# A change to a kernel

A Trainium2 kernel in Tile. Each change is traced through the code before it is run; then its result is given, and at the end why.

## The inputs

From the reference program:

~~~python
D_MODEL = 1024
BATCH = 1
SEQ = 2048
DEPTH = 1
DEC_BATCH = 1
DEC_SEQ = 32
PAST_LEN = 128
CHUNK = 64
WINDOW = 128
WINDOW_CHUNKS = WINDOW // CHUNK
N_HEADS = 8
N_KV_HEADS = 2
HEAD_DIM = 64
GROUP = N_HEADS // N_KV_HEADS
ATTN_DIM = N_HEADS * HEAD_DIM
KV_DIM = N_KV_HEADS * HEAD_DIM
CONV_DIM = 512
CONV_WIDTH = 3
PLE_DIM = 256
ROPE_THETA = 10000.0
EPS = 1e-6
NEG = -1e30
SPLIT_SIZES = (ATTN_DIM, KV_DIM, KV_DIM, ATTN_DIM, CONV_DIM, CONV_DIM, CONV_DIM, CONV_DIM, D_MODEL, D_MODEL)
IN_DIM = 2 * ATTN_DIM + 2 * KV_DIM + 4 * CONV_DIM + 2 * D_MODEL
kernel_name = "hybrid_swa_sink_shortconv_stream_step"
_drawn_inputs = setup_inputs
def setup_inputs(seed: int = 0) -> dict:
    key = jax.random.key(seed)
    ks = jax.random.split(key, 20)
    f32 = jnp.float32
    L = min(WINDOW, PAST_LEN)
    nrm = lambda k_, shape, s: jax.random.normal(k_, shape, f32) * s
    return {
        "x_prompt": nrm(ks[0], (BATCH, SEQ, D_MODEL), 1.0),
        "x_sample": nrm(ks[1], (DEC_BATCH, DEC_SEQ, D_MODEL), 1.0),
        "p_prompt": nrm(ks[2], (DEPTH, BATCH, SEQ, PLE_DIM), 1.0),
        "p_sample": nrm(ks[3], (DEPTH, DEC_BATCH, DEC_SEQ, PLE_DIM), 1.0),
        "cache_k": nrm(ks[4], (DEPTH, DEC_BATCH, L, N_KV_HEADS, HEAD_DIM), 1.0),
        "cache_v": nrm(ks[5], (DEPTH, DEC_BATCH, L, N_KV_HEADS, HEAD_DIM), 1.0),
        "state_conv": nrm(ks[6], (DEPTH, DEC_BATCH, CONV_WIDTH - 1, CONV_DIM), 1.0),
        "ln_g": 1.0 + nrm(ks[7], (DEPTH, D_MODEL), 0.05),
        "w_in": nrm(ks[8], (DEPTH, D_MODEL, IN_DIM), D_MODEL ** -0.5),
        "q_norm_g": 1.0 + nrm(ks[9], (DEPTH, HEAD_DIM), 0.05),
        "k_norm_g": 1.0 + nrm(ks[10], (DEPTH, HEAD_DIM), 0.05),
        "sink": nrm(ks[11], (DEPTH, N_HEADS), 0.5),
        "conv_w": nrm(ks[12], (DEPTH, CONV_WIDTH, CONV_DIM), CONV_WIDTH ** -0.5),
        "w_attn_out": nrm(ks[13], (DEPTH, ATTN_DIM, D_MODEL), ATTN_DIM ** -0.5),
        "w_conv_out": nrm(ks[14], (DEPTH, CONV_DIM, D_MODEL), CONV_DIM ** -0.5),
        "w_o": nrm(ks[15], (DEPTH, D_MODEL, D_MODEL), D_MODEL ** -0.5),
        "w_ple_gate": nrm(ks[16], (DEPTH, D_MODEL, D_MODEL), D_MODEL ** -0.5),
        "w_ple_proj": nrm(ks[17], (DEPTH, PLE_DIM, D_MODEL), PLE_DIM ** -0.5),
    }
def setup_inputs(seed=0):
    import zlib
    import numpy as np
    out = dict(_drawn_inputs(seed))
    spreads = {}
    factors = {'q_norm_g': 8.0, 'sink': 64.0}
    for name, (base, spread) in spreads.items():
        noise = np.random.default_rng([zlib.crc32(name.encode()), seed]).standard_normal(out[name].shape)
        drawn = base * np.exp(spread * noise) if base else spread * noise
        out[name] = __import__('jax').numpy.asarray(drawn.astype(out[name].dtype))
    for name, factor in factors.items():
        out[name] = (out[name] * factor).astype(out[name].dtype)
    return out
~~~

## The kernel

This version passes the check below. Parts that the changes do not touch are left out, as marked.

~~~python
from contextlib import ExitStack
import concourse.bass as bass
import concourse.tile as tile
from concourse import mybir
from concourse._compat import with_exitstack
F32 = mybir.dt.float32
F32R = mybir.dt.float32r
AF = mybir.ActivationFunctionType
ALU = mybir.AluOpType
AX = mybir.AxisListType
P = 128
D = 1024
TP = 2048
TS = 32
TT = TP + TS
KT = 8
HALVES = [(0, 512), (1024, 528)]
QM = 528
BLOCKS = [(0, 512), (512, 512), (1024, 528), (1552, 528)]
# ... lines 20 to 26 stand in the diff
AHEAD = 2
KP = 41
FIRST = 6
SECOND = 4
EPS = 1e-6
SCALE = 0.125
UQ, UGA, UC, UM, UY, UO, UPG, UPP = 0, 6, 10, 26, 42, 50, 58, 66
@with_exitstack
def tile_hybrid_stream_step(ctx: ExitStack, tc: tile.TileContext, x, xT, pT, wu, consts, rope, ckT, cv_dup,
                            ck_raw, cv_raw, yT, kpo, vpo, cpo, kso, vso, cso):
    nc = tc.nc
    add, sub, mul = ALU.add, ALU.subtract, ALU.mult
    const = ctx.enter_context(tc.tile_pool(name="const", bufs=1))
    wp = ctx.enter_context(tc.tile_pool(name="wp", bufs=WB))
    tp = ctx.enter_context(tc.tile_pool(name="tp", bufs=14))
    dram = ctx.enter_context(tc.tile_pool(name="dram", bufs=1, space=bass.MemoryType.DRAM))
    psp = ctx.enter_context(tc.tile_pool(name="psp", bufs=8, space=bass.MemoryType.PSUM))
# ... lines 44 to 46 left out
        return psp.tile([P, 512], F32, tag="ps", name=name)
    def tmp(name, dt=F32, cols=W):
        return tp.tile([P, cols], dt, tag="t", name=name)
    def scratch(name, cols=TT):
        return dram.tile([P, cols], F32, tag=name, name=name)
# ... lines 52 to 66 left out
    now, fin, seq, events = [0.0], [0.0], [0], []
    busy = {"V": 0.0, "S": 0.0, "G": 0.0, "Y": 0.0}
    live = {"ps": 0, "P": 0, "ph": 0, "qs": 0, "q": 0, "r": 0, "z": 0, "ga": 0, "tmp": 0, "wf": 0, "k": 0, "kx": 0, "v": 0}
    limit = {"ps": 8, "P": 2, "ph": 1, "qs": 1, "q": 1, "r": 1, "z": 1, "ga": 2, "tmp": 14, "wf": 8, "k": KP, "kx": 20, "v": NV // 2 - 1}
# ... lines 71 to 78 left out
    def cost(key, op, kw):
        if op == "dma_start":
            return 0.9 if kw.get("accum_op") is not None else 0.57 if key == "G" else 0.42
        n = size(kw["out"])
        if key == "T":
            return max(0.109, 0.00044 * n + 0.0064)
        if key == "S":
            return 0.2 + 0.00082 * n + (0.13 if kw.get("accum_out") is not None else 0.0)
        if key == "G":
            return 2.03 if kw.get("op") == ALU.pow else 0.35 + 0.0021 * n
# ... lines 89 to 91 left out
    class Engine:
        def __init__(self, key, engine):
            self.key, self.engine = key, engine
        def __getattr__(self, op):
            f = getattr(self.engine, op)
            def call(**kw):
                us = cost(self.key, op, kw)
                if self.key == "T":
                    now[0] += us
                    end = now[0]
                else:
                    busy[self.key] = end = max(busy[self.key], now[0]) + us
                if op == "dma_start":
                    if wire[0] is None:
                        end += 6.6 if kw.get("accum_op") is not None else 5.2
# ... lines 107 to 109 left out
                fin[0] = max(fin[0], end)
                return f(**kw)
            return call
    eV, eS, eG, eT, eY = [Engine(*x) for x in (("V", nc.vector), ("S", nc.scalar), ("G", nc.gpsimd), ("T", nc.tensor),
                                           ("Y", nc.sync))]
    def at(us, fn, need=None, rank=0):
        events.append((us, rank, seq[0], fn, need or {}))
# ... lines 117 to 120 left out
    def fits(need):
        return all(busy[n] <= now[0] + 0.35 if t == "@" else live[t] + n + (max(banks[0], floor[0]) if t == "ps" else 0) <= limit[t]
# ... lines 123 to 127 left out
    def go(g, us=None, need=None, rank=0):
        def step():
            fin[0] = now[0]
            try:
                need = next(g)
            except StopIteration:
                return
            if need is None:
                at(fin[0] - 0.1, step, None, rank)
            else:
                at(fin[0] + SEM, step, need, rank)
        at(now[0] if us is None else us, step, need, rank)
    def due():
        while True:
            for e in sorted((e for e in events if e[0] <= now[0]), key=order[0]):
                if fits(e[4]):
                    break
# ... lines 145 to 150 left out
    def idle(us=0.1):
        now[0] += us
        due()
    def restart():
        assert not events
        now[0], banks[0], wire[0] = 0.0, 0, None
        for x in (busy, live):
# ... lines 158 to 160 left out
    z_q = dram.tile([P, 6, TT], F32, tag="z_q", name="z_q")
    z_ga = dram.tile([P, 4, TT], F32, tag="z_ga", name="z_ga")
    z_at = dram.tile([P, 4, TT], F32, tag="z_at", name="z_at")
# ... lines 164 to 167 left out
    def split(hi, lo, src):
        nc.scalar.copy(out=hi, in_=src)
        nc.vector.tensor_tensor(out=lo, in0=src, in1=hi.bitcast(F32), op=sub)
    def split_half(hi, lo, src):
        nc.scalar.activation(out=hi, in_=src, func=AF.Copy, scale=0.5)
        nc.vector.scalar_tensor_tensor(out=lo, in0=src, scalar=0.5, in1=hi.bitcast(F32), op0=mul, op1=sub)
# ... lines 174 to 178 left out
    G = len(groups)
# ... lines 180 to 182 left out
    steps.append([(0, 0, 6)])
# ... lines 184 to 212 left out
    for i in range(G):
        steps += [[(0, i, 7)], [(0, i, 5)]]
        steps += [[(0, i + 1, 6)]] if i + 1 < G else [[seconds.pop(0)] for _ in range(2)]
        steps += [[(0, i, 3)], [(0, i, 4)]]
        while begun <= i + AHEAD and begun < G:
            steps += [[(0, begun, p)] for p in ((1,) if begun < FIRST + SECOND else (1, 2))]
            begun += 1
# ... lines 220 to 240 stand in the diff
    for s in steps:
        for s_ in s:
            key = ("s", *s_) if len(s_) == 3 else ("l", *s_[1:3], tile_of(s_[1], s_[3]))
            if key not in worder:
# ... lines 245 to 251 stand in the diff
    WS = {7: 0, 5: 1, 6: 2, 3: 3}
    raw_of, made, used = {}, [], [0]
    raws = [0]
    ahead, raws_ahead = [4], [2]
    def quad(name):
        return wp.tile([P, 4, P], F32, tag="wf", name=name, bufs=8)
    def load_quad(u, s, name):
        t = quad(name)
        nc.sync.dma_start(out=t, in_=wu[u, :, 4 * s:4 * s + 4, :])
        return t
    sums = {}
    def make_sums(g):
        _, _, u1, u2 = groups[g]
        a11, a21, a22, a12 = [load_quad(u, s, f"a{g}_{i}") for i, (u, s) in
                              enumerate(((u1, 0), (u2, 0), (u2, 1), (u1, 1)))]
        sc = quad(f"sc{g}")
        nc.vector.tensor_tensor(out=sc, in0=a11, in1=a21, op=add)
        nc.vector.tensor_tensor(out=a21, in0=a21, in1=a22, op=add)
        nc.vector.tensor_tensor(out=a11, in0=a11, in1=a21, op=add)
        nc.vector.tensor_tensor(out=a12, in0=a12, in1=a11, op=add)
# ... lines 272 to 288 stand in the diff
        if key[0] == "pp":
            return UPP + key[2] // 2, key[2] % 2
        if key[0] == "B" and key[4] not in WS:
            u = key[2] + key[3]
            return {1: (u, 0), 2: (u, 1), 4: (u + 4, 1)}[key[4]]
        return None
    def load_w(i):
        key = worder[i]
        if key[0] == "q":
            return load_quad(key[2], key[3], f"wr{i}")
        if key[0] == "pp":
# ... lines 300 to 302 left out
        _, h, g, p = key
        _, _, u1, u2 = groups[g]
        if p in (1, 2):
            return load_quad(u1, p - 1, f"wr{i}")
        if h == 0:
            if g not in sums:
                make_sums(g)
            return sums[g].pop(p)
# ... lines 311 to 313 left out
        nc.sync.dma_start(out=t, in_=wsum[g][:, WS[p]])
        return t
    quads_of = {}
    def load_second(g, p, name):
# ... lines 318 to 320 left out
        nc.sync.dma_start(out=t, in_=wsum[g][:, WS[3]])
        return t
    def load_set(gs, p, t, i):
# ... lines 324 to 326 left out
        elif len(gs) == 1:
            d[1] = quad(f"wr{i}")
            nc.gpsimd.tensor_tensor(out=d[1][:, 0:2], in0=d[0][:, 0::2], in1=d[0][:, 1::2], op=add)
        elif t == 1:
# ... lines 331 to 333 left out
            for o, v, w in ((d[1][:, 0:2], a[:, 0::2], b[:, 0::2]), (b[:, 0::2], b[:, 0::2], b[:, 1::2]),
                            (d[1][:, 2:4], a[:, 0::2], b[:, 0::2]), (d[3], a[:, 1::2], d[1][:, 2:4])):
                (nc.vector if p == 2 else nc.gpsimd).tensor_tensor(out=o, in0=v, in1=w, op=add)
            del d[0]
        return d[t] if t == 0 else d.pop(t)
    gone = [0]
    def prefetch(upto):
        upto = min(upto, len(worder))
        while len(made) < upto:
            i = len(made)
            while raws[0] < min(i + raws_ahead[0], len(worder)):
                raw_of[raws[0]] = load_w(raws[0])
                raws[0] += 1
            w = wp.tile([P, 2, 4, P], F32R, tag="w", name=f"w{i}")
            n = 2 if worder[i][0] == "l" and worder[i][3] == (3 if len(worder[i][1]) == 2 else 1) else 4
            split(w[:, 0, :n], w[:, 1, :n], raw_of.pop(i)[:, :n])
            made.append(w)
    def next_w(key):
        i = used[0]
        assert worder[i] == key, (worder[i], key)
        used[0] += 1
        prefetch(gone[0] + ahead[0])
        return made[i]
# ... lines 357 to 360 left out
    def row(name, dt=F32):
        return kp.tile([P, QM], dt, tag="k", name=name)
    def xrow(name, dt=F32):
        return xp.tile([P, QM], dt, tag="x", name=name)
    def pair(name, of=row):
        return of(f"{name}_h", F32R), of(f"{name}_l", F32R)
    def x_split(h, p, k, q, src):
        X[p, k] = pair(f"x{h}_{p}_{k}", xrow if p in (3, 4) or (p == 5 and (k >= 2 or h)) else row)
        split(X[p, k][0][:, :q], X[p, k][1][:, :q], src[:, :q])
    def rms_rows(name, q, mean):
        tiles = [(o, min(P, q - o)) for o in range(0, q, P)]
# ... lines 372 to 381 left out
        for i, (o, n) in enumerate(tiles):
            nc.tensor.transpose(out=rps[o // 512][:, o % 512:o % 512 + n], in_=dg[:n, i], identity=ident[:n, :n])
        nc.scalar.copy(out=rb[:, :min(q, 512)], in_=rps[0][:, :min(q, 512)])
        if q > 512:
            nc.scalar.copy(out=rb[:, 512:q], in_=rps[1][:, :q - 512])
        return rb
    def mean_of_tokens(name, t0):
        def mean(tiles, rs):
# ... lines 390 to 392 left out
            for i, (o, n) in enumerate(tiles):
# ... lines 394 to 397 left out
            nc.vector.scalar_tensor_tensor(out=rs[:, :m], in0=ms[:, 0, :m], scalar=EPS, in1=ms[:, 1, :m],
                                           op0=add, op1=add)
# ... lines 400 to 408 left out
    B, T = {}, {}
# ... lines 410 to 498 left out
    def consume(h, g, r, j, t, pss):
        kind, n, _, _ = groups[g]
# ... lines 501 to 597 left out
        ps = s.pop(b) if q in "BDC" else s[b]
# ... lines 599 to 629 left out
        elif groups[gs[0]][0] in ("Cu", "Bg"):
# ... lines 631 to 637 left out
    def run(todo):
# ... lines 639 to 645 left out
        for key in todo:
# ... lines 647 to 653 left out
        for (h, g, _), pss in zip(todo, banks):
# ... lines 655 to 657 left out
            def copy(name):
                t = tmp(f"{name}{h}_{g}")
                for ps, (c0, cn) in zip(pss, subs):
                    nc.scalar.copy(out=t[:, c0:c0 + cn], in_=ps[:, :cn])
                return t
# ... lines 663 to 715 left out
    def hilo0(h, lo, src, key, after=None):
        yield {"@": "S"}
        eS.copy(out=h, in_=src)
# ... lines 719 to 726 left out
        eY.dma_start(out=t[:, :512], in_=pT[k * P:(k + 1) * P, 512 * b:512 * b + 512])
# ... lines 728 to 732 left out
        eY.dma_start(out=raw, in_=wu[UPP + h // 2, :, 4 * (h % 2):4 * (h % 2) + 4, :])
# ... lines 734 to 737 left out
        eY.dma_start(out=cst, in_=consts)
# ... lines 739 to 742 left out
        eY.dma_start(out=v[:, :q0], in_=xT[k * P:(k + 1) * P, j * q0:(j + 1) * q0])
# ... lines 744 to 761 left out
        tiles = [(o, P) for o in range(0, q0, P)]
# ... lines 763 to 782 left out
        eS.copy(out=rb[:, :q0], in_=rps[:, :q0])
# ... lines 784 to 811 left out
        T[k] = xrow(f"T1_{k}")
# ... lines 813 to 831 left out
    def sums0():
# ... lines 833 to 837 left out
        sc = quad("sc0")
# ... lines 839 to 850 left out
        _, h, g, p = worder[i]
        t = quad(f"wr{i}")
        eY.dma_start(out=t, in_=wu[groups[g][2], :, 4 * (p - 1):4 * p, :])
# ... lines 854 to 864 left out
        eS.copy(out=w[:, 0], in_=src)
# ... lines 866 to 885 left out
    def wait0(keys, ps=0):
        n = 0
        while not all(k in have0 for k in keys) or live["ps"] + ps > 8:
# ... lines 889 to 895 left out
    def product0(bn):
        b, n = bn
        live["ps"] += 1
        ps = bank(f"pp{b}_{n}")
        for k in range(2):
            c = (2 * (n % 2) + k) * P
            w = [x[:, c:c + P] for x in wpp[n // 2]]
            for e, (a, r) in enumerate(((0, 0), (0, 1), (1, 0))):
# ... lines 904 to 909 left out
        go(evict0(b, n, ps), now[0] + SEM, {"tmp": 1, "@": "S"}, -1)
    def evict0(b, n, ps):
        t = tmp(f"pp{b}_{n}")
# ... lines 913 to 918 left out
    def step0(todo):
        p = todo[0][2]
        pss = []
        for key in todo:
# ... lines 923 to 927 left out
            pss.append(s["b" if p == 2 else "a"][0])
        i0 = used[0]
        used[0] += len(todo)
        for k in range(4):
            wait0([(p, k)])
            x = X[p, k]
            for j, ps in enumerate(pss):
                wait0([("w", i0 + j)])
                w = made[i0 + j]
                for e, (a, r) in enumerate(((0, 0), (0, 1), (1, 0))):
# ... lines 938 to 940 left out
        for j, key in enumerate(todo):
            free("w")
            early = p == 2 and key[1] >= FIRST
            go(after0(key, pss[j]), now[0] + SEM,
               {"k" if early else "tmp": 1, "@": "S"} if early or p in (1, 6) else {"@": "V"}, -1)
    def after0(key, ps):
        h, g, p = key
        s = st[h, g]
        if p in (1, 6):
            t = s["s1" if p == 1 else "u2"] = tmp(f"s{p}_{g}")
            eS.copy(out=t[:, :q0], in_=ps[:, :q0])
            return
        if g >= FIRST:
            s["s2"] = row(f"s2_0_{g}")
            eS.copy(out=s["s2"][:, :q0], in_=ps[:, :q0])
# ... lines 956 to 959 left out
        t = s.pop("s1")
        eV.tensor_tensor(out=t[:, :q0], in0=ps[:, :q0], in1=t[:, :q0], op=add)
# ... lines 962 to 964 left out
        kind, n = groups[g][:2]
        if kind == "z":
            eG.dma_start(out=z_q[:, n, :q0], in_=t[:, :q0])
        elif kind == "ga":
# ... lines 969 to 972 left out
            eV.scalar_tensor_tensor(out=th[:, :q0], in0=th[:, :q0], scalar=1.0, in1=t[:, :q0], op0=add, op1=mul)
# ... lines 974 to 984 left out
    with tc.manual_schedule():
        warm = row("warm")
# ... lines 987 to 990 left out
        now[0] = 0.9
        free("k")
        due()
        while fill and fill[0][0][0] == 0:
            wait0(fill[0][1])
            if fill and fill[0][0][0] == 0:
                product0(fill.pop(0)[0])
        for todo in steps[:NS - 1]:
            step0(todo)
        while fill:
            wait0(fill[0][1])
            if fill:
                product0(fill.pop(0)[0])
        step0(steps[NS - 1])
        while events or todo_loads:
            idle()
            if not (set(live) - {"w", "tmp", "ps", "k"} and events) and not todo_loads and not events:
                break
    raws[0] = len(made)
    ahead[0] = WB
    gone[0] = used[0]
    at_step = {x: i for i, todo in enumerate(steps) for x in todo}
    refills = {}
    pairs_ = [gs for gs in sets if len(gs) == 2]
    for p, at_ in ((2, (0, G - 1, 2)), (1, (1, pairs_[1], 2, "E")), (6, (1, pairs_[3], 2, "E")), (7, (1, pairs_[5], 2, "E")),
                 (5, (1, pairs_[7], 2, "E")), (3, (1, pairs_[9], 2, "E")), (4, (1, sets[0][1], 6))):
# ... lines 1017 to 1023 stand in the diff
            continue
        if todo[0][:2] == (0, 0) and todo[0][2] in (3, 4):
            make_x(todo[0][2])
        run(todo)
        if todo[0] == (1, G - 1, 6):
            conv_rows(0)
            conv_rows(1)
# ... lines 1031 to 1034 left out
        if todo[0] in sums_at:
            quad_sums(*sums_at[todo[0]])
# ... lines 1037 to 1054 left out
    VH, VL = atile([P, NV, P], "VH"), atile([P, NV, P], "VL")
# ... lines 1056 to 1062 left out
    def sink_attention(name, ng, lhs, krhs, cn, e_out, norm, keys, sk, done, last, lag):
        GG = 2 * ng
        SS = []
        for kv in range(2):
# ... lines 1067 to 1071 left out
            SS.append(s)
        if last:
            free("qs")
        yield {}
        for kv in range(2):
            eS.copy(out=SS[kv][:, :ng, cn:cn + 1], in_=sk[:, kv * ng:(kv + 1) * ng].unsqueeze(2))
# ... lines 1078 to 1102 left out
        fin[0] += lag
# ... lines 1104 to 1106 left out
        for q0 in range(0, len(keys), 512 // w):
            qs = keys[q0:q0 + 512 // w]
            pp = bank(f"PT_{name}_{q0}")
            for i, (ins, kp_, vh, vl) in enumerate(qs):
                for j, src in enumerate(ins):
                    eT.transpose(out=pp[:kp_, i * w + j * P:i * w + (j + 1) * P], in_=src, identity=ident)
# ... lines 1113 to 1116 left out
            while i < len(qs):
                e = i
                while e < len(qs) and qs[e][1] == qs[i][1]:
                    e += 1
                n = qs[i][1]
                parts.append((ph[:n, i * w:e * w], pl[:n, i * w:e * w], pp[:n, i * w:e * w]))
                i = e
            pts += [(ph[:n, i * w:(i + 1) * w], pl[:n, i * w:(i + 1) * w], vh[:n], vl[:n])
                    for i, (_, n, vh, vl) in enumerate(qs)]
        yield {}
        free("P")
        for h, _, src in parts:
            eS.copy(out=h, in_=src)
        yield {}
        for x, (h, lo, src) in enumerate(parts):
            if x:
                yield None
            eV.tensor_tensor(out=lo, in0=src, in1=h.bitcast(F32), op=sub)
# ... lines 1135 to 1149 left out
    def attention(e):
# ... lines 1151 to 1160 left out
        eY.dma_start(out=zq[:, :, :n], in_=z_q[:, 0:4, cols])
        zkv = tmp(f"zkv{b}_{i}", cols=256).rearrange("p (j c) -> p j c", j=2)
        eY.dma_start(out=zkv[:, :, :n], in_=z_q[:, 4:6, cols])
        cs = sm.tile([P, 2, 64], F32, tag="cs", name=f"cs{b}_{i}")
        eY.dma_start(out=cs[:n], in_=rope[cols])
# ... lines 1166 to 1176 left out
        fin[0] = now[0]
# ... lines 1178 to 1187 left out
        fin[0] = max(fin[0], ab_done)
# ... lines 1189 to 1203 left out
        for h, _, src in vs:
# ... lines 1205 to 1217 left out
        for h, lo, src in vs:
            eV.tensor_tensor(out=lo, in0=src, in1=h.bitcast(F32), op=sub)
        fin[0] = busy["V"]
# ... lines 1221 to 1225 left out
        fin[0] = max(pow_done, busy["V"])
# ... lines 1227 to 1251 left out
        qs = sm.tile([P, nch, 2, 4, ch], F32R, tag="qs", name=f"qs{b}_{i}", bufs=1)
        src = pqt.rearrange("p (j a) -> p j a", j=4)[:, :, :n].rearrange("p j (c t) -> p c j t", c=nch)
        half = [(slice(64 * kv, 64 * kv + 64), slice(64 - 64 * kv, 128 - 64 * kv), kv) for kv in range(2)]
        eS.copy(out=kh, in_=pk2)
        for r, _, kv in half:
# ... lines 1257 to 1268 left out
        atile_ = sm.tile([P, 4, P], F32, tag="at", name=f"at{b}_{i}")
# ... lines 1270 to 1289 left out
        def chunk(c):
            m = 8 * b + 2 * i + c
            lo = max(0, 2 - m)
            w0 = (2 * i + c) * 64
            E = sm.tile([P, 2, 2, 194], F32, tag="E", name=f"E{m}")
            Pb = sm.tile([P, 2, 3, 2, 64], F32, tag="P", name=f"P{m}")
# ... lines 1296 to 1326 left out
        while b not in ac_open:
# ... lines 1328 to 1330 left out
    ac_open = {0, 1}
# ... lines 1332 to 1334 left out
    def hilo(scale, h, lo, src, nt, key, release=None):
        h, lo, src = h[:, :nt], lo[:, :nt], src[:, :nt]
# ... lines 1337 to 1357 left out
        eS.copy(out=KSH[:, :, 0:P], in_=kc)
# ... lines 1359 to 1367 left out
    def load_rows(u, name, src, b):
        t0, nt = blk(b)[:2]
        u[name] = (row if name == "tk" else tmp)(f"{name}{b}_{u['n']}")
        eY.dma_start(out=u[name][:, :nt], in_=src[:, t0:t0 + nt])
    units = []
    def unit(b, n, name, ws_, act, loads, done):
        units.append(dict(b=b, n=n, kind=name, name=f"{name}{b}_{n}", w=ws_, act=act, loads=loads, done=done, got=0))
    def put(dst, t, b, then=None):
        t0, nt = blk(b)[:2]
        eY.dma_start(out=dst[:, t0:t0 + nt], in_=t[:, :nt])
# ... lines 1378 to 1381 left out
    def done_yB(u, ps, c0, cn, end):
        tb, b = u["tb"], u["b"]
        eV.scalar_tensor_tensor(out=tb[:, c0:c0 + cn], in0=tb[:, c0:c0 + cn], scalar=1.0, in1=ps[:, :cn],
                               op0=add, op1=mul)
        yield {}
        banks[0] -= 1
        if end:
            go(put(z_t[1][u["n"]], tb, b, drop()))
    def done_pp(u, ps, c0, cn, end):
        eS.mul(out=u["pp"][:, c0:c0 + cn], in_=ps[:, :cn], mul=0.5)
        yield {}
        banks[0] -= 1
        if end:
            go(put(z_pp[u["n"]], u["pp"], u["b"], drop()))
    mT, rT = {}, {}
    F, XB = {}, {}
    def done_yA(u, ps, c0, cn, end):
        b, n, tk = u["b"], u["n"], u["tk"]
        t0, nt = blk(b)[:2]
        eV.scalar_tensor_tensor(out=tk[:, c0:c0 + cn], in0=tk[:, c0:c0 + cn], scalar=1.0, in1=ps[:, :cn],
                               op0=add, op1=mul)
# ... lines 1403 to 1406 left out
        if "tc" in u:
            eV.tensor_tensor(out=tk[:, :nt], in0=tk[:, :nt], in1=u["tc"][:, :nt], op=add)
        else:
            eG.dma_start(out=tk[:, :nt], in_=z_t[1][n][:, t0:t0 + nt], accum_op=add)
# ... lines 1411 to 1413 left out
        F[b // 2, UO, n // 4, b % 2, n % 4] = tk
    def big_x(s, x, scale):
        m = blk(2 * s)[1]
        def wait(ps, k):
            while not all(("XB", s, x, v, k) in have for v in ps):
# ... lines 1419 to 1421 left out
        for p in BO[x]:
            for k in range(4):
                q = [(s, x, i, j, k) for i, j in {1: [(0, 0)], 2: [(1, 0)], 6: [(1, 1), (0, 1)], 4: [(1, 0)]}.get(p, [])]
                while not all(v in F for v in q):
                    yield {}
                yield from wait({6: (1,), 5: (7, 6) if x == UPG else (7, 6, 2), 4: (2, 6)}.get(p, ()), k)
                b11, b12, b21, b22 = [F.get((s, x, i, j, k)) for i in range(2) for j in range(2)]
# ... lines 1429 to 1431 left out
                elif p == 6:
# ... lines 1433 to 1436 left out
                elif p == 7:
                    src = b12
                elif p == 5:
                    src, release = b12, lambda: free("k")
                    neg(src, b11, b22)
                    if x == UO:
                        neg(b21, b11, b21)
                    yield {}
                    if x == UO:
                        free("k")
                elif p == 3:
                    src, release = b22, lambda: free("k")
                elif x == UO:
# ... lines 1450 to 1457 left out
                go(hilo(scale, *XB[s, x, p, k], src, m, ("XB", s, x, p, k), release))
                yield {}
    big = {(s, x, n): {} for s in range(2) for x in (UO, UPG) for n in range(4)}
    def big_done(u, pss):
# ... lines 1462 to 1465 left out
        def copy(t):
            for ps, c0, cn in pss:
                eS.copy(out=t[:, c0:c0 + cn], in_=ps[:, :cn])
            return t
        def combine_(o, t, op):
            for ps, c0, cn in pss:
                eV.tensor_tensor(out=o[:, c0:c0 + cn], in0=t[:, c0:c0 + cn], in1=ps[:, :cn], op=op)
        def drop_banks():
            banks[0] -= len(pss)
        while not all(("e", s, x, n, v) in have for v in BIG_AFTER.get((x, p), ())):
            yield {}
        end = None
# ... lines 1478 to 1485 stand in the diff
            t, c12 = row(f"c21_{name}"), g["c12"]
            g["c21"] = t
            for ps, c0, cn in pss:
                eV.scalar_tensor_tensor(out=t[:, c0:c0 + cn], in0=ps[:, :cn], scalar=-1.0, in1=c12[:, c0:c0 + cn],
                                       op0=mul, op1=sub)
        elif p == 5:
            t = (row if x == UO else tmp)(f"c22_{name}")
            combine_(t, g["c21"], sub)
            end = 1, 1, t, "tmp"
        elif p == 3:
            combine_(g["c12"], g["c12"], add)
            end = 0, 1, g["c12"], "k"
        else:
            combine_(g["c21"], g["c21"], sub)
# ... lines 1500 to 1506 stand in the diff
    def big_end(u, i, j, t, tag):
        s, x, n = u["s"], u["x"], u["n"]
        k = n + 4 * i
        t0, m = blk(2 * s + j)[:2]
        t, cols = t[:, :m], slice(t0, t0 + m)
        if x == UO:
            eG.dma_start(out=t, in_=xT[k * P:(k + 1) * P, cols], accum_op=add)
            yield {}
            eY.dma_start(out=z_r[k][:, cols], in_=t)
            yield {}
            F[s, UPG, i, j, n] = t
# ... lines 1518 to 1520 left out
        while u["got"] > now[0]:
            yield {}
        eV.scalar_tensor_tensor(out=t, in0=t, scalar=1.0, in1=u["pp"][:, :m], op0=add, op1=mul)
        if "rs" in u:
            eV.tensor_tensor(out=t, in0=t, in1=u["rs"][:, :m], op=add)
        yield {}
        free("tmp", 1 + ("rs" in u))
        if "rs" not in u:
            eG.dma_start(out=t, in_=z_r[k][:, cols], accum_op=add)
            yield {}
# ... lines 1531 to 1537 stand in the diff
    def big_unit(s, x, n, p):
        i, j = {1: (0, 0), 2: (0, 0), 7: (1, 1), 5: (1, 1), 3: (0, 1), 6: (1, 0), 4: (1, 0)}[p]
        loads = []
        if x == UPG and p in (5, 3, 2, 4):
            loads = [("pp", z_pp[n + 4 * i])]
            if s and (n == 3 and p in (2, 4) or p == 4):
                loads.append(("rs", z_r[n + 4 * i]))
        units.append(dict(b=2 * s + j, n=n, p=p, x=x, s=s, kind="B", name=f"b{s}{x}_{n}_{p}", w=[("B", s, x, n, p)],
                          act=[()] * 4, loads=loads, got=0))
    def run_big(u):
        s, x, n, p = u["s"], u["x"], u["n"], u["p"]
# ... lines 1549 to 1555 stand in the diff
        if fresh:
            pss = []
            for e, (c0, cn) in enumerate(subs):
                while banks[0] + live["ps"] >= 8:
                    idle()
                banks[0] += 1
                pss.append((bank(f"b{s}{x}_{n}_{p}_{e}"), c0, cn))
# ... lines 1563 to 1568 left out
        for y, (ps, c0, cn) in enumerate(pss):
            for k in range(4):
                while ("XB", s, x, p, k) not in have or w_ready.get(wi, 1e9) > now[0]:
                    idle()
                hi, lo = [v[:, k] for v in W2[wi]]
                xh, xl = XB[s, x, p, k]
                for e, (w, r) in enumerate(((hi, xh), (hi, xl), (lo, xh))):
                    while begin and begin[0][0] <= work[0]:
                        begin.pop(0)[1]()
                    eT.matmul(out=ps[:, :cn], lhsT=w, rhs=r[:, c0:c0 + cn], start=fresh and k == 0 and e == 0,
# ... lines 1579 to 1581 left out
                if n == 3 and y == len(pss) - 1:
                    free("k", 2)
                    free("kx", 2)
        w_over(wk)
        go(big_done(u, pss), now[0] + SEM, BIG_NEED.get((x, p)), -1)
        floor[0] = 2
    def unit_of(kind, b, n):
# ... lines 1589 to 1595 stand in the diff
    for x in plan:
        if x[0] == "B":
            big_unit(*x[1:])
        else:
            unit_of(*x)
    def operand(key):
        return {"yc": lambda b, k: yc[b, k], "p": lambda b, k: prow[b][k], "ac": lambda b, k: acs[b][k]}[key[0]](*key[1:])
    prow = {}
    def split_rows(scale, pr, src, key, b):
        t0, nt = blk(b)[:2]
        t = tmp(f"{key[0]}f{key[1]}_{key[2]}")
        eY.dma_start(out=t[:, :nt], in_=src[:, t0:t0 + nt])
        yield {"k": 2}
        go(hilo(scale, *pr(), t, nt, key, drop()))
# ... lines 1610 to 1615 left out
    def load_p(b):
        for k in range(2):
            go(split_rows(1.0, lambda k=k: p_pair(b, k), pT[k * P:(k + 1) * P], ("p", b, k), b), now[0] + k,
               {"tmp": 1})
    def load_conv(b):
        for c in range(4):
            go(split_rows(0.5, lambda c=c: conv_pair(b, c), z_y[c], ("yc", b, c), b), now[0] + c, {"tmp": 1})
    for b in range(3):
        have.update({("yc", b, c): True for c in range(4)})
    widx = {}
# ... lines 1626 to 1633 stand in the diff
            assert worder[i] == key, (worder[i], key)
            used[0] += 1
            widx[key] = i
        return widx[key]
    def w_over(key):
        widx.pop(key)
        def give():
            room["w"] += 1
        at(now[0] + 0.5, give, None, -4)
    def split_w(i):
        room["w"] -= 1
        w = wp.tile([P, 2, 4, P], F32R, tag="w", name=f"w{i}")
        W2[i] = h, lo = w[:, 0], w[:, 1]
        src = raw_of.pop(i)
        eS.copy(out=h, in_=src)
        yield {}
        eV.tensor_tensor(out=lo, in0=src, in1=h.bitcast(F32), op=sub)
        yield {}
        w_ready[i] = now[0]
        room["wf"] += 1
    x_at, load_at = [0], [0]
    LEAD, LOOK = 2, 11
    def next_loads():
        while load_at[0] < min(x_at[0] + LEAD + 1, len(units)):
            u = units[load_at[0]]
            in_k = sum(name == "tk" for name, _ in u["loads"])
            if not fits({"tmp": len(u["loads"]) - in_k, "k": in_k}) or busy["Y"] > now[0] + 0.5:
                break
            for name, src in u["loads"]:
                take({"k" if name == "tk" else "tmp": 1})
                if src is None:
                    u[name] = tmp(f"{name}{u['b']}_{u['n']}")
                else:
                    fin[0] = 0.0
                    load_rows(u, name, src, u["b"])
                    u["got"] = max(u["got"], fin[0])
            u["loaded"] = True
# ... lines 1671 to 1694 stand in the diff
        due()
        for x, u in enumerate(units):
            x_at[0] = x
            b = u["b"]
            subs = blk(b)[2]
            n = len(u["act"])
            while not u.get("loaded"):
                idle()
            if u["kind"] == "B":
                run_big(u)
                continue
            for j, (c0, cn) in enumerate(subs):
                while banks[0] + live["ps"] >= 8:
# ... lines 1708 to 1710 left out
                for i, key in enumerate(u["act"]):
                    wk = u["w"][i // 4]
                    wi = w_of(wk, u)
                    while key not in have or w_ready.get(wi, 1e9) > now[0]:
                        idle()
                    k = i % 4 + (2 * (u["n"] % 2) if wk[0] == "pp" else 0)
                    hi, lo = [v[:, k] for v in W2[wi]]
                    a = operand(key)
                    for e, (w, r) in enumerate(((hi, a[0]), (hi, a[1]), (lo, a[0]))):
                        while begin and begin[0][0] <= work[0]:
                            begin.pop(0)[1]()
# ... lines 1722 to 1727 left out
                go(u["done"](u, ps, c0, cn, j == len(subs) - 1), max(now[0] + SEM, u["got"]), None, -1)
            kind = u["kind"]
            if kind == "pp":
                free("k", 4 if u["n"] == 7 else 0)
            elif u["n"] == (NA[b] if kind == "yA" else range(8))[-1]:
                free("k", 8)
        while events:
            idle(0.5)
    T, t = {}, 0.0
    for u in units:
        T[u["name"]] = t
# ... lines 1739 to 1745 stand in the diff
        begin.append((t, lambda e=e: go(attention(e), None, {"z": 1, "tmp": 2})))
# ... lines 1747 to 1753 stand in the diff
            yield from big_x(s, UPG, 1.0)
    begin.append((T["yA0_4"], lambda: go(big_rows())))
    begin.append((T[f"yA1_{NA[1][0]}"], lambda: go(load_cache(), None, {"tmp": 2})))
    begin.sort(key=lambda x: x[0])
    pump[0] = next_loads
    with tc.manual_schedule():
# ... lines 1760 to 1762 left out
def _units(w_in, w_a, w_b, w_o, w_pg, w_pp):
    import numpy as np
    def unit(w):
        return w.reshape(8, P, P).transpose(1, 0, 2)
    def heads(base):
        return [np.r_[base + 64 * j:base + 64 * j + 64, base + 64 * (4 + j):base + 64 * (4 + j) + 64] for j in range(4)]
    q0, k0, v0, ga0, b0, c0, u0, gc0, ma0, mb0 = 0, 512, 640, 768, 1280, 1792, 2304, 2816, 3328, 4352
    cols = heads(q0) + [np.r_[o:o + P] for o in (k0, v0)] + heads(ga0)
    for c in range(4):
        cols += [np.r_[o + c * P:o + (c + 1) * P] for o in (c0, u0, b0, gc0)]
    cols += [np.r_[o + n * P:o + (n + 1) * P] for o in (ma0, mb0) for n in range(8)]
    us = [unit(w_in[:, c]) for c in cols]
    wy = np.concatenate([w_a[np.concatenate(heads(0))], w_b], axis=0)
    for w in (wy, w_o, w_pg):
        us += [unit(w[:, n * P:(n + 1) * P]) for n in range(8)]
    pp = w_pp.reshape(2, P, 8, P).transpose(1, 2, 0, 3).reshape(P, 2, 8, P)
    us += [pp[:, 0], pp[:, 1]]
    return np.ascontiguousarray(np.stack(us))
def kernel(**inputs):
# ... lines 1782 to 1799 left out
    consts = np.concatenate([
        np.eye(P, dtype=f),
        np.broadcast_to(np.concatenate([a["q_norm_g"][0], a["k_norm_g"][0]])[None], (P, P)),
        a["ln_g"][0].reshape(KT, P).T,
        np.repeat(sink.reshape(4, 2).T, 64, axis=0),
        np.repeat(sink.reshape(2, 4).T, 32, axis=0),
# ... lines 1806 to 1808 left out
    arr = {
        "consts": consts,
        "x": xt,
        "xT": xt.T,
        "pT": pt.T,
        "wu": _units(a["w_in"][0], a["w_attn_out"][0], a["w_conv_out"][0], a["w_o"][0], a["w_ple_gate"][0], a["w_ple_proj"][0]),
# ... lines 1815 to 1823 left out
    for name, v in arr.items():
        v = np.ascontiguousarray(v)
        arrays["in_" + name] = v
        args[name] = nc.dram_tensor("in_" + name, v.shape, mybir.dt.from_np(v.dtype), kind="ExternalInput").ap()
    for name, s in outs.items():
        args[name] = nc.dram_tensor("out_" + name, s, F32, kind="ExternalOutput").ap()
# ... lines 1830 to 1833 left out
    y = np.ascontiguousarray(g["yT"].T)
# ... lines 1835 to 1839 left out
~~~

## The check

Each version is built for the chip and then run in the instruction-level simulator with its race detector on. The run must end, and the outputs must be finite and agree with the reference within bounds. A version can fail by a data race, a semaphore race, a deadlock, NaN or inf, wrong values, a read of memory that it has not written, or a refusal by the build. The simulator fills memory that was never written with NaN and refuses most reads of bytes that still belong to an earlier tile. Tile gives a tile its slot at its first write; tiles of one tag take their slots in the order in which the code first writes them, while other ready work may be reordered; a deadlock over slots is found when the kernel is built.

## Change 1, to the kernel above

~~~diff
--- before.py
+++ after.py
@@ -20,7 +20,7 @@
 T3 = 1536
 TILES = [(P * i, P) for i in range(12)] + [(T3, TS)] + [(T3 + TS + P * i, P) for i in range(4)]
 W = 532
-NV = 10
+NV = 8
 NC = 2 * P + 34
 WB = 5
 WARM = 5
@@ -220,21 +220,25 @@
     steps += [[x] for x in seconds + rest]
     NB = len(BLOCKS)
     BO = {UO: (2, 1, 6, 7, 5, 3, 4), UPG: (1, 6, 7, 5, 3, 2, 4)}
-    NA = {0: (4, 5, 6, 7, 0, 1, 2, 3), 1: (0, 4, 1, 5, 2, 6, 3, 7), 2: (4, 5, 6, 7, 0, 1, 2, 3), 3: (4, 5, 6, 7, 0, 1, 2, 3)}
+    NA = [((4, 5, 6, 7, 0, 1, 2, 3), (0, 4, 1, 5, 2, 6, 3, 7))[b % 2] for b in range(NB)]
     def products_of(s_, x):
         def pairs_of(p, r):
             return [("B", s_, x, n, v) for e in (0, 2) for v in (p, r) for n in (e, e + 1)]
         out = {p: [("B", s_, x, n, p) for n in range(4)] for p in (2, 7, 4)}
-        out[1], out[5] = pairs_of(1, 6), pairs_of(5, 3)
+        out[5] = pairs_of(5, 3)
+        if x == UPG:
+            out[1] = pairs_of(1, 6)
+        else:
+            out.update({p: [("B", s_, x, n, p) for n in range(4)] for p in (1, 6)})
         return [v for p in BO[x] if p in out for v in out[p]]
     plan = [("yB", b, n) for n in range(2) for b in range(3)] + [("yB", 3, n) for n in range(2)]
     plan += [("yB", b, n) for n in range(2, 8) for b in range(4)]
     plan += [("pp", 2, n) for n in range(8)] + [("yA", 0, n) for n in NA[0]]
-    first = products_of(0, UO)
-    plan += first[:4] + [("pp", 3, n) for n in range(8)] + [("yA", 1, n) for n in NA[1]] + first[4:]
+    first, second = products_of(0, UO), products_of(1, UO)
+    plan += first[:8] + [("pp", 3, n) for n in range(8)] + [("yA", 1, n) for n in NA[1]] + first[8:]
     plan += products_of(0, UPG)
-    plan += [("yA", b, n) for n in NA[2] for b in (2, 3)]
-    plan += products_of(1, UO) + products_of(1, UPG)
+    plan += [("yA", 2, n) for n in NA[2]] + second[:8] + [("yA", 3, n) for n in NA[3]] + second[8:]
+    plan += products_of(1, UPG)
     def tile_of(gs, q):
         return "AB GF DE C".split().index(next(x for x in "AB GF DE C".split() if q in x)) if len(gs) == 2 else q == "C"
     worder = []
@@ -245,7 +249,7 @@
                 worder.append(key)
     for kind, b, n, *p in plan:
         key = {"B": (kind, b, n, *p), "yB": ("q", 0, UY + n, 1), "pp": ("pp", b, n // 2),
-               "yA": ("q", min(b, 2), UY + n, 0)}[kind]
+               "yA": ("q", b, UY + n, 0)}[kind]
         if key not in worder:
             worder.append(key)
     wsum = {g: dram.tile([P, 4, 4, P], F32, tag=f"ws{g}", name=f"ws{g}") for g in range(G)}
@@ -272,17 +276,20 @@
         sums[g] = {7: sc, 5: a21, 6: a11, 3: a12, 4: a22}
         for p, i in WS.items():
             nc.gpsimd.dma_start(out=wsum[g][:, i], in_=sums[g][p])
-    quad_sum = {(x, n): dram.tile([P, 4, 4, P], F32, tag=f"qs{x}_{n}", name=f"qs{x}_{n}") for x in (UO, UPG) for n in range(4)}
+    quad_sum = {(x, n): dram.tile([P, 4, 2, 4 * P], F32, tag=f"qs{x}_{n}", name=f"qs{x}_{n}") for x in (UO, UPG) for n in range(4)}
     def quad_sums(x, n):
         t = {}
         for name, u, e in (("a11", n, 0), ("a21", n + 4, 0), ("a22", n + 4, 1), ("a12", n, 1)):
-            t[name] = tmp(f"{name}_{x}_{n}")[:, :512].rearrange("p (a b) -> p a b", a=4)
-            nc.sync.dma_start(out=t[name], in_=wu[x + u, :, 4 * e:4 * e + 4, :])
-        t["sc"] = tmp(f"sc_{x}_{n}")[:, :512].rearrange("p (a b) -> p a b", a=4)
+            t[name] = tmp(f"{name}_{x}_{n}")[:, :512]
+            nc.sync.dma_start(out=t[name].rearrange("p (a b) -> p a b", a=4), in_=wu[x + u, :, 4 * e:4 * e + 4, :])
+        t["sc"] = tmp(f"sc_{x}_{n}")[:, :512]
         for o, v, w in (("sc", "a11", "a21"), ("a21", "a21", "a22"), ("a11", "a11", "a21"), ("a12", "a12", "a11")):
             nc.vector.tensor_tensor(out=t[o], in0=t[v], in1=t[w], op=add)
         for p, o in ((7, "sc"), (5, "a21"), (6, "a11"), (3, "a12")):
-            nc.gpsimd.dma_start(out=quad_sum[x, n][:, WS[p]], in_=t[o])
+            h, lo = tmp(f"qh{p}_{x}_{n}", F32R)[:, :512], tmp(f"ql{p}_{x}_{n}", F32R)[:, :512]
+            split(h, lo, t[o])
+            nc.gpsimd.dma_start(out=quad_sum[x, n][:, WS[p], 0], in_=h.bitcast(F32))
+            nc.gpsimd.dma_start(out=quad_sum[x, n][:, WS[p], 1], in_=lo.bitcast(F32))
     def raw_key(key):
         if key[0] == "q":
             return key[2:]
@@ -1017,7 +1024,7 @@
         refills[at_step[at_]] = p
     after = {at_step[1, pairs_[9], 2, "C"]: sets[0]}
     after.update({at_step[1, sets[i - 1][-1], 5]: sets[i] for i in range(1, len(sets))})
-    sums_at = {(0, 1 + 2 * n + e, 6): (x, n) for n in range(4) for e, x in enumerate((UO, UPG))}
+    sums_at = {(0, 3 + 2 * (n + 4 * e), 6): (x, n) for n in range(4) for e, x in enumerate((UO, UPG))}
     prep = [at_step[0, g, 7] for g in range(7, G)]
     for i, todo in enumerate(steps):
         if i < NS:
@@ -1478,8 +1485,12 @@
         if p == (2 if x == UO else 1):
             g["c11"] = copy((tmp if x == UO else row)(f"c11_{name}"))
         elif p in (1, 2):
+            if x == UO:
+                g["c12"] = copy(row(f"c12_{name}"))
             combine_(g["c11"], g["c11"], add)
             end = 0, 0, g["c11"], "k"
+        elif p == 6 and x == UO:
+            combine_(g["c12"], g["c12"], add)
         elif p == 6:
             g["c12"] = copy(row(f"c12_{name}"))
         elif p == 7:
@@ -1500,7 +1511,7 @@
             end = 1, 0, g["c21"], "k"
         yield {}
         have["e", s, x, n, p] = True
-        if p not in (1, 5):
+        if p != 5 and (p != 1 or x == UO):
             drop_banks()
         if end:
             go(big_end(u, *end), None, None, -1)
@@ -1531,7 +1542,7 @@
         eY.dma_start(out=yT[k * P:(k + 1) * P, cols], in_=t)
         yield {}
         free(tag)
-    BIG_NEED = {(UO, 2): {"tmp": 1}, (UO, 6): {"k": 1}, (UO, 7): {"k": 1}, (UO, 5): {"k": 1},
+    BIG_NEED = {(UO, 2): {"tmp": 1}, (UO, 1): {"k": 1}, (UO, 7): {"k": 1}, (UO, 5): {"k": 1},
                 (UPG, 1): {"k": 1}, (UPG, 6): {"k": 1}, (UPG, 7): {"k": 1}, (UPG, 5): {"tmp": 1}}
     BIG_AFTER = {(UO, 1): (2,), (UO, 6): (1,), (UO, 7): (6,), (UO, 5): (7,), (UO, 3): (5,), (UO, 4): (5,),
                  (UPG, 6): (1,), (UPG, 7): (6,), (UPG, 5): (7,), (UPG, 3): (5,), (UPG, 2): (1,), (UPG, 4): (5,)}
@@ -1549,7 +1560,7 @@
         g = big[s, x, n]
         subs = blk(2 * s)[2]
         floor[0] = 3 * len(subs)
-        fresh = p not in (6, 3)
+        fresh = p != 3 and (p != 6 or x == UO)
         if not fresh:
             while ("e", s, x, n, {6: 1, 3: 5}[p]) not in have:
                 idle()
@@ -1589,7 +1600,7 @@
         if kind == "yB":
             unit(b, n, "yB", [("q", 0, UY + n, 1)], [("yc", b, c) for c in range(4)], [("tb", z_t[1][n])], done_yB)
         elif kind == "yA":
-            unit(b, n, "yA", [("q", min(b, 2), UY + n, 0)], [("ac", b, j) for j in range(4)],
+            unit(b, n, "yA", [("q", b, UY + n, 0)], [("ac", b, j) for j in range(4)],
                  [("tk", z_t[0][n])] + ([("tc", z_t[1][n])] if n in NA[b][-2:] else []), done_yA)
         else:
             unit(b, n, "pp", [("pp", b, n // 2)], [("p", b, k) for k in range(2)], [("pp", None)], done_pp)
@@ -1626,8 +1637,8 @@
     W2 = {i: (made[i][:, 0], made[i][:, 1]) for i in range(used[0], len(made))}
     w_ready = {i: 0.5 for i in W2}
     room = {"w": WB - len(W2), "wf": 8}
-    n_load, to_split, landed = [raws[0]], list(range(len(made), raws[0])), {i: 3.0 for i in range(raws[0])}
-    room["wf"] -= len(to_split)
+    n_load, n_split, landed = [raws[0]], [len(made)], {i: 3.0 for i in range(raws[0])}
+    room["wf"] -= raws[0] - len(made)
     def w_of(key, u):
         if key not in widx:
             i = used[0]
@@ -1671,24 +1682,36 @@
             load_at[0] += 1
         while n_load[0] < min(len(worder), used[0] + LOOK) and busy["Y"] < now[0] + 0.5:
             i = n_load[0]
-            key = worder[i]
+            if not raw_key(worder[i]):
+                n_load[0] += 1
+                continue
             fin[0] = 0.0
             if room["wf"] < 1:
                 break
             room["wf"] -= 1
             t = quad(f"wr{i}")
-            if raw_key(key):
-                uu, e = raw_key(key)
-                eY.dma_start(out=t, in_=wu[uu, :, 4 * e:4 * e + 4, :])
-            else:
-                eY.dma_start(out=t, in_=quad_sum[key[2:4]][:, WS[key[4]]])
+            uu, e = raw_key(worder[i])
+            eY.dma_start(out=t, in_=wu[uu, :, 4 * e:4 * e + 4, :])
             raw_of[i] = t
             landed[i] = fin[0] + 0.5
-            to_split.append(i)
             n_load[0] += 1
-        if to_split and landed[to_split[0]] <= now[0] and room["w"] > 0 and busy["S"] < now[0] + (
-                0.3 if to_split[0] > used[0] + 2 else 1.5):
-            go(split_w(to_split.pop(0)))
+        while n_split[0] < len(worder) and room["w"] > 0:
+            i = n_split[0]
+            key = worder[i]
+            if raw_key(key):
+                if landed.get(i, 1e9) > now[0] or busy["S"] >= now[0] + (0.3 if i > used[0] + 2 else 1.5):
+                    break
+                go(split_w(i))
+            else:
+                if busy["Y"] >= now[0] + 0.5:
+                    break
+                room["w"] -= 1
+                w = wp.tile([P, 2, 4, P], F32R, tag="w", name=f"w{i}")
+                W2[i] = w[:, 0], w[:, 1]
+                fin[0] = 0.0
+                eY.dma_start(out=w.bitcast(F32).rearrange("p a b c -> p a (b c)"), in_=quad_sum[key[2:4]][:, WS[key[4]]])
+                w_ready[i] = fin[0] + 0.5
+            n_split[0] += 1
     work = [0.0]
     last_use = {k: x for x, u in enumerate(units) for k in u["w"]}
     def run_units():
@@ -1739,7 +1762,7 @@
         t += 3 * len(u["act"]) * sum(0.00044 * cn + 0.0064 for _, cn in blk(u["b"])[2])
     GAP = 7.0
     begin = []
-    e1, e2 = T[f"yA1_{NA[1][0]}"], T[f"b0{UPG}_0_2"]
+    e1, e2 = T[f"yA1_{NA[1][0]}"], T[f"yA2_{NA[2][0]}"]
     left.update({0: 4, 1: 4, 2: 5, 3: 5})
     for e in range(len(TILES)):
         t = 11 * e if e < 8 else e1 - 30 + (e2 - e1) * (e - 8) / 9
@@ -1747,7 +1770,8 @@
     begin.append((T["yB0_6"], lambda: load_p(2)))
     begin.append((T[f"yA0_{NA[0][4]}"], lambda: load_p(3)))
     begin.append((T["yB0_0"], lambda: load_conv(3)))
-    begin.append((T[f"b0{UPG}_0_2"], lambda: ac_open.update((2, 3))))
+    begin.append((T[f"b0{UPG}_0_2"], lambda: ac_open.add(2)))
+    begin.append((T[f"b1{UO}_0_2"], lambda: ac_open.add(3)))
     def big_rows():
         for s in range(2):
             yield from big_x(s, UO, 0.5)
~~~

### Trace

1. Diff in order.
   - `NV` 10→8: VH/VL shapes, `limit["v"]` 4→3.
   - `NA` by `b % 2`; `products_of` splits UO's p=1 and p=6; `plan` and the yA weight keys reordered.
   - `quad_sum` becomes [P,4,2,512]; `quad_sums` stores hi and lo halves, using eight more "t" tiles.
   - `sums_at` moves to groups 3..17.
   - `big_done`, `BIG_NEED`, `fresh`: UO p=1 and p=6 no longer share banks.
   - `n_split` replaces `to_split`; `next_loads` loops over splits and loads ready halves straight into "w".
   - `e2`, and `ac_open` for blocks 2 and 3.

2. NV. VH and VL lose 2·512 bytes each per partition, so space shrinks. `limit["v"]` is 8//2−1 = 3. The code that takes v slots is left out, so nothing is concluded from it.

3. Plan. `first[:8]` is UO p=2 n0..3, then p=1 n0..3. `first[8:]` is p=6, 7, the 5/3 pairs, 4. All seven products appear once. `NA` is a list of four tuples, and `NA[b]`, `NA[1][0]`, `NA[2][0]` index it legally. The yA key `("q", b, UY+n, 0)` is the same in `worder` and `unit_of`. For b=0..3 each n has its own weight; `raw_key` returns `key[2:]` = (UY+n, 0). `w_of` asserts `worder[i] == key`, and units walk the plan in the same order, so the assert holds.

4. UO arithmetic. Is c12 still M1+M6? At p=1, `g["c12"] = copy(...)` takes M1, then `combine_(g["c11"], g["c11"], add)` adds M1 to M2. At p=6, `combine_(g["c12"], g["c12"], add)` adds M6 from fresh banks. Same sum as the old accumulation in PSUM. Banks: `p != 5 and (p != 1 or x == UO)` drops at UO p=1 and again at p=6; `fresh` is true at both. UPG keeps the old path. The "k" need moves from (UO,6) to (UO,1), where the row is now first written. The counts balance.

5. `quad_sums` tiles. Five "t" tiles, then pairs. a22 dies after the second add, so the first hi/lo pair raises the peak to four plus two = six of 14 slots. How many other "t" tiles live then depends on left-out lines of `run`. The groups 3, 5, …, 17 are below G: units 0..41 in pairs suggest 21 groups, although the list itself is left out.

6. DMA of the halves. Source `h.bitcast(F32)` [P,512] to an F32 DRAM slice: no cast. The load has `w.bitcast(F32).rearrange("p a b c -> p a (b c)")`, shape [P,2,512], from `quad_sum[...][:, WS[p]]`, shape [P,2,512], both F32. The Trainium skill's DMA page says a float32r destination casts and needs GpSimd; the bitcast avoids that on `eY`. The bytes were already rounded by `split`. Whether the builder objects to F32R weights written by an F32 DMA is not settled by the printed lines.

7. `next_loads`, split loop. Which line reduces `room["w"]` for a raw key? The branch is `go(split_w(i))`, and `room["w"] -= 1` is the first line inside the generator. `go` ends in `at(now[0] if us is None else us, step, need, rank)`, and `at` appends to `events`; `next(g)` runs only when `due` picks the event. So inside `while n_split[0] < len(worder) and room["w"] > 0`, a raw iteration leaves `room["w"]` unchanged. It leaves `busy["S"]` unchanged too, since no `eS.copy` has been emitted. The former `if` launched at most one per call.

8. Could `landed` stop the loop? First trip by hand. At entry four weights are made ahead, `room["w"]` = 5−4 = 1, and one raw is held (`raws_ahead` 2), with `landed` 3.0; its split takes that one slot. `room["wf"]` is 7 at entry, and `used[0] + LOOK` = used+11 lets about six more raws load at once. Each `eY` load costs about 0.42 plus 5.2 µs. The first weight, yB n=0, is over only after yB3_0: seven units at about 12·0.23 ≈ 2.8 µs each, near 20 µs. By then all about six held raws have landed. `w_over` raises the room to 1.

9. At that call i = first split has `landed` ≤ now and `room["w"]` = 1. `busy["S"]` is compared with the same `now[0]` on every trip, with threshold 0.3 as i is beyond used+2. If the first trip passes, the second to sixth pass as well; the loop ends only at a raw that has not landed. About six `split_w` generators are queued against one free slot, and the room becomes about −5. The keys here are yB and pp, all raw, so the direct-DMA branch plays no part.

10. Slots. Call the made weights w0..w4 (n=0..4) and the new ones w5..w10. w5 takes w0's slot. w6 needs w1's, freed after yB3_1, the next unit. w7 needs w2's, after four units of n=2. w8 needs w3's, after four more of n=3. The six `eS.copy(out=h, ...)` cost about 0.62 µs each, so with their `eV.tensor_tensor(out=lo, ...)` they are emitted within about 5 µs, while PE has emitted one or two units.

11. Can PE reach the end of n=3 without VectorE? `done_yB` evicts through `eV.scalar_tensor_tensor`. The evictions of the n=2 and n=3 units are emitted after the lo of w8. `run_units()` runs under `tc.manual_schedule()`, so VectorE's instructions keep the order in which they are written. The n=2 and n=3 units need at least eight banks at one each, and more where a 528-column block needs two (a bank holds 512 fp32), so 12 against 8 in all. PE therefore waits for an eviction behind lo(w8); lo(w8) waits for copy(w8); copy(w8) waits for w3's slot; w3's slot waits for PE. The ring closes.

12. Does anything unseen break it? `pump` calls `next_loads` from left-out lines of `due`, but no event can run within the while loop itself. A negative room only stops later launches; those queued have no `need`, so `fits({})` lets them through. The tile order stays w5, w6, …, so no slot is gained by reordering.

13. Remaining places. `e2` at the first yA2 unit and `ac_open.add(3)` at `T[f"b1{UO}_0_2"]`: both names exist, since `second[:8]` starts with ("B",1,UO,0,2). Block 3's rows open before yA3. The "k" total there is partly left out.

14. Weighing. The arithmetic, shapes and names of the change hold as far as printed. The riskiest formal point is the F32 DMA into F32R weights, which the page leaves open. Met first is the split loop: it tests a count that is lowered only later, so weights are written into "w" slots whose readers sit behind the same engines' queues. The forecast is a deadlock over slots, found when the kernel is built.

Verdict before the run: it deadlocks (chance of passing: 17 in 100).

### Result

The version deadlocked.

~~~text
DeadlockException: Deadlock detected!
Tile w364_10601 (needed by I-10602, InstTensorCopy from kernel.py::111) is waiting for a slot of tag 'w' of pool 'wp' (bufs=5); all of that tag's slots are held by w359_10213, w360_10229, w361_10299, w362_10597, w363_10599.
Tile yB3_2_1_10728 (needed by I-10729, InstMatmult from kernel.py::111) is waiting for a slot of tag 'ps' of pool 'psp' (bufs=8); all of that tag's slots are held by pkv0_2_10677, pq0_2_10672, pqt0_0_10529, yB0_2_0_10595, yB1_2_0_10637, yB2_2_0_10665, yB2_2_1_10692, yB3_2_0_10706.
If the tiles on a line above must be live at the same time, raise bufs= for their tag or give some of them another tag.
  line 1854, in kernel: with tile.TileContext(nc, schedule_with_timeline_sim=True) as tc:
~~~

## Trying a fix

Steps 7 to 11 found it: `room["w"]` falls only inside `split_w`. The tiles w362, w363 and w364 come from one burst. w364's copy waits for w359, which yB3_2 still reads, while yB3_2_1 waits for a `ps` bank. The launch itself must take the room.

~~~diff
--- before.py
+++ after.py
@@ -1653,5 +1653,4 @@
         at(now[0] + 0.5, give, None, -4)
     def split_w(i):
-        room["w"] -= 1
         w = wp.tile([P, 2, 4, P], F32R, tag="w", name=f"w{i}")
         W2[i] = h, lo = w[:, 0], w[:, 1]
@@ -1702,5 +1701,8 @@
                 if landed.get(i, 1e9) > now[0] or busy["S"] >= now[0] + (0.3 if i > used[0] + 2 else 1.5):
                     break
+                room["w"] -= 1
                 go(split_w(i))
+                n_split[0] += 1
+                break
             else:
                 if busy["Y"] >= now[0] + 0.5:
~~~

Room is now taken at launch, so no split is queued without a slot whose readers are already emitted. The `break` restores one split per call, so `busy["S"]` is fresh and a direct load does not overtake a queued split. Tracing had already reached the end of the context, which favours the shapes and bitcasts. The remaining risks are a later deadlock over `k`, `tmp` or `ps` in the reordered plan, and the values of the directly loaded halves. Chance of passing: 77 in 100.

The patched version passed the check.

The run bears out that the loop launched splits ahead of the slots. It does not show that the launch had to take the room, since the `break` alone also restores the one launch per call of the first kernel, which lowered the count inside `split_w` and passed. That `room["w"]` falls only inside `split_w` holds for a raw key; the direct-load branch lowers it at once. The patched version was not run on a chip. The patch cures the fault for the check and keeps the change. The `break` was not tested apart from the moved decrement and may be more than needed. It gives up several launches in one call. That `busy["S"]` is fresh by the next call, and that no direct load overtakes a queued split, rests on left-out lines of `due`.

## Why change 1 failed

The rule that decides the case comes from the code and the message: under `tc.manual_schedule()`, a slot request emitted ahead of the readers that must free the slot deadlocks when those readers wait in turn for work queued behind the request. A guard protects a slot only if each launch lowers the count before the next test. The first kernel lowered it inside `split_w` as well, but its `if` launched at most one split per call. On VectorE the ring needs in-order issue, which `tc.manual_schedule()` around `run_units()` gives at the build.

On a chip. The build stops while the instructions are being ordered, so no program exists and nothing reaches a chip.

The trace in hindsight. The forecast of a deadlock was right, and step 7 decided it. Step 10 is right that "w7 needs w2's", which matches the message if w0 stands for w357. Step 11 puts the ring at the wrong weight in "lo(w8) waits for copy(w8); copy(w8) waits for w3's slot": it closes one weight earlier, at w7, during the n=2 units. Steps 8 and 9 also place the burst too early, at the call after yB3_0: by the numbers in the message, w362 to w364 (10597 to 10601) come after the first bank of yB0_2 (10595), so after yB3_1 as well, and the room may then have been 2 and not 1. Its "12 against 8 in all" is not what fills the banks: n=2 alone needs 1+1+2+2 = 6, and three attention banks, which the step omits, make 9 against 8. The count of "about six" queued splits in step 9 is an estimate; the message shows three of them, w362 to w364. The patched version keeps the load through `w.bitcast(F32)`, so the doubt in step 6 is settled for the build and the simulator. Steps 2, 5 and 13 leaned on left-out lines.

To carry over. When an `if` that launches deferred work becomes a `while` guarded by a slot count, check that the count is lowered before the next test and not inside a generator that runs later.
